# A change to a kernel

A Trainium2 kernel in raw Bass. Each change is traced through the code before it is run; then its result is given, and at the end why.

## The inputs

From the reference program:

~~~python
D_MODEL = 1024
BATCH = 1
SEQ = 256
DEPTH = 2
GRID_W = 64
CTX_LEN = 256
D_MIX = D_MODEL
F_GROUPS = 4
F_GROUP_DIM = 64
F_WIDTH = F_GROUPS * F_GROUP_DIM
MLA_HEADS = 8
QK_NOPE_DIM = 64
QK_ROPE_DIM = 32
V_HEAD_DIM = 64
MLA_WIDTH = MLA_HEADS * V_HEAD_DIM
Q_LORA_RANK = 256
KV_LORA_RANK = 128
CONV_WIDTH = D_MIX - F_WIDTH - MLA_WIDTH
CONV_KERNEL = 31
D_IN = F_WIDTH + Q_LORA_RANK + KV_LORA_RANK + QK_ROPE_DIM + 2 * CONV_WIDTH
SPLITS = (F_WIDTH,
          F_WIDTH + Q_LORA_RANK,
          F_WIDTH + Q_LORA_RANK + KV_LORA_RANK,
          F_WIDTH + Q_LORA_RANK + KV_LORA_RANK + QK_ROPE_DIM)
D_FF = 4 * D_MODEL
N_MOD = 6
ROPE_BASE = 10000.0
ROPE_AXIS_DIM = QK_ROPE_DIM // 2
ATTN_SCALE = (QK_NOPE_DIM + QK_ROPE_DIM) ** -0.5
Q_BLOCK = 128
EPS = 1e-6
DEPTH_2 = 1
N_BRANCH = 3
MIX_W = D_MODEL // 2
RWKV_HEAD = 64
RWKV_HEADS = MIX_W // RWKV_HEAD
RWKV_DECAY_RANK = 64
RWKV_A_RANK = 64
RWKV_G_RANK = 128
RWKV_GN_EPS = RWKV_HEAD * 1e-5
S5_GROUP = 16
def setup_inputs(seed=0):
    out = dict(first_inputs(seed))
    for name, value in second_inputs(seed + 1).items():
        if name != "x":
            out[name + "_2"] = value
    return out
def setup_inputs(seed=0):
    import zlib
    import numpy as np
    out = dict(_drawn_inputs(seed))
    spreads = {}
    factors = {'norm1_g': 3.886,
     'q_norm_g': 8.0,
     'kv_norm_g': 8.0,
     'b_dw': 8.0,
     'conv_ln_g': 4.95,
     'conv_ln_b': 8.0,
     'norm_mix_2': 3.165,
     'rw_w_up_2': 2.75,
     'rw_a0_2': 5.663,
     'rw_k_k_2': 64.0,
     'rw_k_a_2': 7.025,
     'rw_ln_w_2': 37.313,
     'rw_ln_b_2': 41.993,
     's5_a_re_2': 64.0,
     's5_a_im_2': 38.024,
     's5_b_re_2': 52.368,
     's5_b_im_2': 54.104,
     's5_c_re_2': 54.04,
     's5_c_im_2': 52.2,
     's5_log_step_2': 42.744,
     's5_b_glu_2': 64.0,
     'gla_norm_2': 7.646,
     'norm_mem_2': 8.0,
     'norm_xattn_2': 8.0,
     'norm_ffn_2': 17.091,
     'ffn_conv_b_2': 17.455,
     'norm_final_2': 7.968}
    for name, (base, spread) in spreads.items():
        noise = np.random.default_rng([zlib.crc32(name.encode()), seed]).standard_normal(out[name].shape)
        drawn = base * np.exp(spread * noise) if base else spread * noise
        out[name] = __import__('jax').numpy.asarray(drawn.astype(out[name].dtype))
    for name, factor in factors.items():
        out[name] = (out[name] * factor).astype(out[name].dtype)
    return out
~~~

## The kernel

This version passes the check below. Parts that the changes do not touch are left out, as marked.

~~~python
from contextlib import ExitStack
import numpy as np
import concourse.bass as bass
from concourse import mybir
F32 = mybir.dt.float32
ALU = mybir.AluOpType
ACT = mybir.ActivationFunctionType
AX = mybir.AxisListType.X
P = 128
T = 256
D = 1024
KD = D // P
LAYERS = 2
N_MOD = 6 * KD
HEADS, NOPE, ROPE, DV = 8, 64, 32, 64
# ... lines 16 to 25 left out
DFF = 4 * D
ATTN_SCALE = float(NOPE + ROPE) ** -0.5
MIX = 512
RH, RD = 8, 64
CHUNK = 64
NCH = T // CHUNK
# ... lines 32 to 38 left out
TILES_PER_CHUNK = 16
MOD_BLOCKS = N_MOD // 4
MOD_FIRST = 2 * KD // 4
# ... lines 42 to 46 left out
TAPS_EARLY = 46
# ... lines 48 to 57 stand in the diff
        for n in range(cols // P):
            for k in range(rows // P):
                out.append(((name, layer, n, k), array, layer, [(r0 + k * P, P, c0 + n * P, P)]))
    def z_tile(l, n, k):
# ... lines 62 to 69 left out
            return [(k * P, P, F_COLS + (n - 4) * P, P)]
# ... lines 71 to 76 stand in the diff
        for k in range(KD):
# ... lines 78 to 81 left out
    for l in range(LAYERS):
# ... lines 83 to 105 left out
        for n in range(WO_EARLY):
            for k in range(6):
                out.append((("wo", l, n, k), "w_o", l, [(k * P, P, n * P, P)]))
        gemm("pw2", "w_pw2", l, DC, DC)
# ... lines 110 to 117 stand in the diff
        out.append((("gkd", 0, 0, k), "w_in_2", 0, [(k * P, P, GLA0 + 1024, 16)]))
# ... lines 119 to 164 left out
for _n, _l, _c in VECTORS:
# ... lines 166 to 177 stand in the diff
    t["ones"] = np.ones((P, P))
# ... lines 179 to 184 left out
    norm = 1.0 / np.sqrt(T * 64)
    t["cn"] = (np.cos(ang) * norm).reshape(2, P, T).transpose(1, 0, 2).reshape(P, 2 * T)
    t["sn"] = (-np.sin(ang) * norm).reshape(2, P, T).transpose(1, 0, 2).reshape(P, 2 * T)
    pos = np.arange(T)
# ... lines 189 to 191 left out
    rope[64:96, :T] = 1.0
# ... lines 193 to 199 stand in the diff
    t["m_dt"] = (r < c) & (c // 16 == r // 16)
# ... lines 201 to 207 left out
    return np.concatenate([t[n] for n, _ in TABLES], 1).astype(np.float32)
def two_blocks(nc, weights, vectors, table_in, x_in, ctx_in, mem_in, c_in, s5b_in, s5c_in, out):
    stream = weight_stream()
    at = {key: i for i, (key, _, _, _) in enumerate(stream)}
    n_chunks = len(stream) // TILES_PER_CHUNK
    with ExitStack() as ctx:
        def sb(name, shape, dt=F32):
            return ctx.enter_context(nc.sbuf_tensor(name, shape, dt))
        def sem(name):
            return ctx.enter_context(nc.semaphore(name))
        xT = sb("xT", [P, KD, 2 * T])
        hT = sb("hT", [P, KD, 2 * T])
        ring = sb("ring", [P, SLOTS, TILES_PER_CHUNK, P])
        arena = sb("arena", [P, 16, 4 * T])
        aux = sb("aux", [P, 7, 4 * T])
        spare = sb("spare", [P, 4, 4 * T])
        tab = sb("tab", [P, NTAB])
        vec = sb("vec", [P, NCOL])
        modc = sb("modc", [P, LAYERS, N_MOD, 2])
        gain = sb("gain", [P, 2 * LAYERS, KD, 2])
# ... lines 228 to 234 left out
        def table(name):
            a, b = TAB[name]
            return tab[:, a:b]
# ... lines 238 to 242 left out
        flat = arena[:, :, :].rearrange("p a b -> p (a b)")
        hid = flat.rearrange("p (n t) -> p n t", n=DFF // P)
# ... lines 245 to 258 left out
        auxf = aux[:, :, :].rearrange("p a b -> p (a b)")
        sq = auxf[:, 0:4096].rearrange("p (n t) -> p n t", n=8)
# ... lines 261 to 263 left out
        fyT = auxf[:, 5632:6656].rearrange("p (n t) -> p n t", n=2)
# ... lines 265 to 273 stand in the diff
            return spare[:, i, :].rearrange("p (n t) -> p n t", t=T)
        xs = slice(T, 2 * T)
# ... lines 276 to 280 left out
        g_log, g_b = page(7)[:, 0:2, :], page(7)[:, 2:4, :]
# ... lines 282 to 287 left out
        s5b = spare[:, 0, :].rearrange("p (r n c) -> p r n c", r=2, n=S5T)
        s5bb = spare[:, 1, :].rearrange("p (r n c) -> p r n c", r=2, n=S5T)
        s5bt = spare[:, 2, :].rearrange("p (r g m) -> p r g m", r=2, g=4)
        s5c = spare[:, 3, :].rearrange("p (r n c) -> p r n c", r=2, n=S5T)
# ... lines 292 to 296 left out
        r_r, r_k, r_v, r_wg, r_lw, r_a, r_g, r_kk, r_b, r_e, r_at, r_kh, r_rt, r_a2, r_k2, r_bon = [page(i) for i in range(16)]
# ... lines 298 to 321 left out
        landed = [sem(f"slot{s}_landed") for s in range(SLOTS)]
        chunks_used = sem("chunks_used")
        names = ("small_loaded", "x_loaded", "stored", "act_order", "dve_order", "pool_order")
        names += ("silu_c", "squares", "h_ready", "ctx_scaled", "h_ctx_ready", "lora_squares", "cq_ready", "ckv_ready", "kr_turned", "kr_spread",
                  "q_nope", "max_ready", "prob_ready", "sum_ready", "conv_scaled", "conv_done", "conv_centred", "conv_act", "hidden",
# ... lines 327 to 333 stand in the diff
            b, n = plan[key]
            eng.wait_ge(bank_full[b], n)
        def taken(eng, key):
            b, n = plan[key]
            eng.wait_ge(bank_free[b], n)
        def bank(key):
            return ps[:, plan[key][0], :]
        def signaller(eng, order):
            count = {}
            def did(ins, name=None, key=None, wait=True):
                s = bank_free[plan[key][0]] if key is not None else S[name or order]
                at_key = ("bank", plan[key][0]) if key is not None else (name or order)
                ins.then_inc(s, 1)
                if wait:
                    if key is not None:
                        eng.wait_ge(s, plan[key][1])
                    else:
                        count[at_key] = count.get(at_key, 0) + 1
                        eng.wait_ge(s, count[at_key])
                elif key is None:
                    count[at_key] = count.get(at_key, 0) + 1
                return ins
            return did
        def side(l):
            return slice(0, 2 * T) if l == 0 else slice(T, 2 * T)
        def sides(l):
            return (0, 1) if l == 0 else (1,)
# ... lines 361 to 370 left out
        kept_turns = nc.dram_tensor("kept_turns", (P, 4, 2, 4 * T), F32).ap()
# ... lines 372 to 374 left out
        def _(pe):
# ... lines 376 to 379 left out
            def open_bank(key, pool="run"):
                b = pools[pool][turn[pool] % len(pools[pool])]
                turn[pool] += 1
                if uses[b]:
                    pe.wait_ge(bank_free[b], uses[b])
                uses[b] += 1
                plan[key] = (b, uses[b])
                return ps[:, b, :]
            def weight(key, wide=1):
                i = at[key]
                c, j = divmod(i, TILES_PER_CHUNK)
                while state["chunk"] < c:
                    if state["chunk"] >= 0:
                        state["owed"] += 1
                    state["chunk"] += 1
                    n = state["chunk"]
                    pe.wait_ge(landed[n % SLOTS], 16 * (n // SLOTS + 1))
                assert state["chunk"] == c
                if wide > 1:
                    assert j + wide <= TILES_PER_CHUNK
                    return ring[:, c % SLOTS, j:j + wide, :].rearrange("p a b -> p (a b)")
                return ring[:, c % SLOTS, j, :]
            def mm(o_, lhsT, rhs, start=True, stop=True, done=None):
                ins = nc.tensor.matmul(o_, lhsT, rhs, start=start, stop=stop, skip_group_check=True)
                if done is not None:
                    ins.then_inc(bank_full[plan[done][0]], 1)
                elif state["owed"]:
                    ins.then_inc(chunks_used, state["owed"])
                    state["owed"] = 0
            def gemm(name, l, n, K, rhs, o_, key, m=P, ready=None):
                for k in range(K):
                    if ready is not None:
                        ready(k)
                    w = weight((name, l, n, k))
                    mm(o_, w[:, 0:m], rhs(k), k == 0, k == K - 1, key if k == K - 1 else None)
# ... lines 415 to 439 left out
            def norm_stat_step(key, norm, k, s, K=KD):
                if k == 0:
                    open_bank(key, "hold")
                pe.wait_ge(S["squares"], KD * norm + k + 1)
                mm(bank(key)[:, s], ones, sq[:, k, s], k == 0, k == K - 1, key if k == K - 1 else None)
# ... lines 445 to 452 left out
            for l in range(LAYERS):
                s = side(l)
                for i, n in enumerate(Z_ORDER):
                    key = ("z", l, n)
                    sz = slice(0, 2 * T) if n in (2, 3) else s
# ... lines 458 to 464 stand in the diff
                    if l == 0:
# ... lines 466 to 574 left out
                for n in range(2):
                    key = ("pw2", l, n)
                    o_ = open_bank(key)
                    gemm("pw2", l, n, 2, lambda k: cact[:, k, s], o_[:, s], key,
                         ready=lambda k: pe.wait_ge(S["conv_act"], 2 * l + k + 1))
                for n in range(2):
                    taken(pe, ("pw2", l, n))
                for n in range(KD + 2):
                    if n < KD:
# ... lines 584 to 586 left out
                        for k in range(6 if early else 0, KD):
# ... lines 588 to 616 stand in the diff
            def hs(k):
# ... lines 618 to 778 left out
            def product(name, lhs, rhs, needs=()):
                for half in range(2):
                    for nd in needs:
                        taken(pe, (nd, half))
                    blocks((name, half), lhs, rhs, (2 * half, 2 * half + 1))
# ... lines 784 to 924 left out
        def _(act):
# ... lines 926 to 929 left out
            def squares(k, s, src_ready=None):
                if src_ready is not None:
                    taken(act, src_ready)
                did(f(sq[:, k, s], xT[:, k, s], ACT.Square), "squares", wait=False)
# ... lines 934 to 941 left out
            def table_of(func):
                did(f(warm[:, 0:1], eps6, func))
            root(("st", 0), rinv, slice(0, 2 * T), 1.0 / D)
            def mod_rows_out(l, q):
                key = ("modp", l, q)
                finished(act, key)
                did(f(mod_rows[:, q % 2, :], bank(key), ACT.Copy), key=key, wait=False)
            for q in range(MOD_FIRST):
                mod_rows_out(0, q)
            def modulated(norm, l, g, which, s_list):
                for k in range(KD):
                    act.wait_ge(S["scaled"], KD * norm + k + 1)
                    if k == 0:
                        act.wait_ge(S["gains"], norm + 1)
                    for sd in s_list:
# ... lines 957 to 962 stand in the diff
                    root(("st", 2), rinv, slice(0, 2 * T), 1.0 / D)
                if l == 0:
                    modulated(0, 0, 0, 0, (0, 1))
                else:
                    modulated(2, 1, 2, 0, (1,))
                    for k in range(KD):
                        act.wait_ge(S["ctx_scaled"], k + 1)
                        did(f(hT[:, k, 0:T], hT[:, k, 0:T], ACT.Identity, bias=modc[:, 1, k, 0:1], scale=gain[:, 2, k, 0:1]),
                            "h_ctx_ready", wait=False)
# ... lines 972 to 1039 left out
                for k in range(2):
                    act.wait_ge(S["conv_scaled"], 2 * l + k + 1)
                    did(f(cact[:, k, s], conv[:, k, s], ACT.Silu, bias=col("conv_ln_b", l, k),
                          scale=col("conv_ln_g", l, k)), "conv_act")
# ... lines 1044 to 1046 left out
                table_of(ACT.Sqrt)
# ... lines 1048 to 1081 stand in the diff
            def flat2(pg, half):
                return pg[:, 2 * half:2 * half + 2, :].rearrange("p a t -> p (a t)")
            def copied(key, dst, func=ACT.Copy, n=T, m=P, wait=False, **kw):
                finished(act, key)
                did(f(dst, bank(key)[0:m, 0:n], func, **kw), key=key, wait=wait)
# ... lines 1087 to 1168 left out
            def product(name, dst):
                for half in range(2):
                    copied((name, half), flat2(dst, half), n=512)
# ... lines 1172 to 1240 left out
        def _(pool):
            did = signaller(pool, "pool_order")
            for l in range(LAYERS):
# ... lines 1244 to 1247 left out
                for t in range(len(todo)):
                    nk = key_tiles(todo[t][2]) * P
# ... lines 1250 to 1263 stand in the diff
                        S[f"s5_back{g % 2}"], 16)
            for i in range(2):
                pool.wait_ge(S[f"s5_spilled{i}"], 32)
# ... lines 1267 to 1296 left out
        def _(dve):
# ... lines 1298 to 1310 left out
            def scaled(norm, s, key, name="scaled"):
                taken(dve, key)
                did(v.reciprocal(rinv[:, s], rinv[:, s]))
                for k in range(KD):
                    did(v.tensor_tensor(hT[:, k, s], xT[:, k, s], rinv[:, s], ALU.mult), name, wait=False)
# ... lines 1316 to 1322 stand in the diff
                did(ts(q[2], q[2], 1.0 / (2 * np.pi), None, ALU.mult))
# ... lines 1324 to 1342 left out
                did(tt(q[12], q[9], ar, ALU.mult))
# ... lines 1344 to 1379 stand in the diff
            for l in range(LAYERS):
# ... lines 1381 to 1460 left out
                taken(dve, ("cvar", l))
# ... lines 1462 to 1469 stand in the diff
                            ss = slice(sd * T, (sd + 1) * T)
                            ins = v.scalar_tensor_tensor(xT[:, n, ss], bank(key)[:, ss],
                                                         modc[:, l, gate + n, sd:sd + 1], xT[:, n, ss], ALU.mult, ALU.add)
                            did(ins, key=key if sd == 1 else None, wait=False)
                residual("wo", 2 * KD)
# ... lines 1475 to 1483 stand in the diff
                return pg[:, 2 * half:2 * half + 2, :].rearrange("p a t -> p (a t)")
# ... lines 1485 to 1491 left out
            for k in range(KD):
                did(stt(hT[:, k, xs], xT[:, k, xs], both[:, k:k + 1], rinv2[:, 0:T], ALU.mult, ALU.mult), "h2_ready", wait=False)
# ... lines 1494 to 1517 left out
            did(stt(g_tmp[:, :, :], g_log[:, :, :], -1.0, g_log[:, :, :], ALU.mult, ALU.max), "gla_dve")
# ... lines 1519 to 1526 stand in the diff
# ... lines 1527 to 1610 left out
            for n in range(4):
                did(stt(r_bon[:, n, :], r_r[:, n, :], col("rw_r_k_2", 0, n), r_k[:, n, :], ALU.mult, ALU.mult),
# ... lines 1613 to 1620 stand in the diff
                recip(flat2(r_e, half))
# ... lines 1622 to 1752 left out
            for k in range(KD):
                did(stt(xT[:, k, xs], xT[:, k, xs], col("norm_final_2", 0, k), rinv[:, xs], ALU.mult, ALU.mult), "result",
                    wait=False)
        @block.sync
# ... lines 1757 to 1763 stand in the diff
            for c in range(n_first):
                sp.dma_start(ring[:, c, :, :], weights[c, :, :, :]).then_inc(landed[c], 16)
            with sp.Fori(1, n_chunks // SLOTS) as i:
                for c in range(SLOTS):
                    sp.wait_ge(chunks_used, i * SLOTS + (c - SLOTS + 1))
                    sp.dma_start(ring[:, c, :, :], weights[i * SLOTS + c, :, :, :]).then_inc(landed[c], 16)
            sp.wait_ge(S["result"], KD)
            sp.dma_start(out, xT[:, :, T:2 * T]).then_inc(S["stored"], 16)
            sp.wait_ge(S["stored"], 16)
# ... lines 1773 to 1776 left out
    for key, array, layer, pieces in weight_stream():
# ... lines 1778 to 1784 left out
        parts, width = [], 0
# ... lines 1786 to 1823 left out
    for name, order in (("s5_b_re_2", (0, 1, 2)), ("s5_b_im_2", (0, 1, 2)), ("s5_c_re_2", (0, 2, 1)), ("s5_c_im_2", (0, 2, 1))):
# ... lines 1825 to 1833 left out
    out = nc.dram_tensor("result", (P, KD, T), F32, kind="ExternalOutput").ap()
# ... lines 1835 to 1839 left out
~~~

## The check

Each version is built for the chip and then run in the instruction-level simulator with its race detector on. The run must end, and the outputs must be finite and agree with the reference within bounds. A version can fail by a data race, a semaphore race, a deadlock, NaN or inf, wrong values, a read of memory that it has not written, or a refusal by the build. The simulator fills memory that was never written with NaN and refuses most reads of bytes that still belong to an earlier tile.

## Change 1, to the kernel above

~~~diff
--- before.py
+++ after.py
@@ -48,10 +48,24 @@
 BRANCH_ORDER = [(n, b) for n in range(3) for b in (1, 2)] + [(n, 0) for n in range(3)]
 BRANCH_ORDER += [(n, b) for n in range(3, D // 128) for b in (1, 2, 0)]
 LAG = 3
-SLOTS = 5
+SLOTS = 4
 ROUND = 12582912.0
 TWO_PI = 6.2831850
 DECAY = float(np.exp(-0.5))
+PAIRS1 = DFF // P // 2
+PAIRS2 = KD // 2
+PRODUCTS = (("a11", "b11"), ("a12", "b21"), ("s4", "b22"), ("s1", "t1"), ("s3", "t3"), ("s2", "t2"), ("a22", "t4"))
+PLACE = {"p1": 0, "p2": 1, "p3": 2, "p5": 3, "p7": 4, "p6": 5, "p4": 6}
+ROLES = {"a11": 0, "a12": 1, "s1": 2, "a22": 3}
+SUMS = {"s2": 0, "s3": 1, "s4": 2}
+def mlp_order(l):
+    halves = 2 if l == 0 else 1
+    per = PAIRS1 // halves
+    out = []
+    for hf in range(halves):
+        out += [("m1", hf, p, 0, 1) for p in range(hf * per, hf * per + per)]
+        out += [("m2", hf, p, g, per // 4) for p in range(PAIRS2) for g in range(per // 4)]
+    return out
 def weight_stream():
     out = []
     def gemm(name, array, layer, rows, cols, n_tiles=None, r0=0, c0=0):
@@ -71,6 +85,9 @@
         return [(k * P, P, A_COLS + (n - 6) * P, P)]
     def aligned():
         while len(out) % 4:
+            out.append((("pad", len(out)), None, 0, []))
+    def whole():
+        while len(out) % TILES_PER_CHUNK:
             out.append((("pad", len(out)), None, 0, []))
     def mod(l, q):
         aligned()
@@ -110,8 +127,16 @@
         for n in range(KD):
             for k in range(6 if n < WO_EARLY else 0, KD):
                 out.append((("wo", l, n, k), "w_o", l, [(k * P, P, n * P, P)]))
-        gemm("mlp1", "w_mlp1", l, D, DFF)
-        gemm("mlp2", "w_mlp2", l, DFF, D)
+        whole()
+        for what, hf, p, g, n in mlp_order(l):
+            for role in range(4):
+                for j in range(4):
+                    c = 2 * p + role // 2
+                    if what == "m1":
+                        r, array = j + 4 * (role % 2), "w_mlp1"
+                    else:
+                        r, array = 2 * (4 * (n * hf + g) + j) + role % 2, "w_mlp2"
+                    out.append(((what, l, hf, p, g, role, j), array, l, [(r * P, P, c * P, P)]))
     gemm("glain", "w_in_2", 0, D, 1024, c0=GLA0)
     gemm("glago", "w_in_2", 0, D, MIX, c0=GLA0 + 1024 + 16)
     for k in range(KD):
@@ -166,12 +191,13 @@
     COL[_n, _l or 0] = NCOL
     NCOL += _c
 TABLES = [("ident", P), ("ones", P), ("headones", P), ("dft", 2 * P), ("cn", 2 * T), ("sn", 2 * T), ("rope", 2 * T),
-          ("scan", 4 * T), ("eye", 64), ("m_d", 64), ("m_dt", 64), ("m_o", 64), ("m_lt", 64), ("m_le", 64),
-          ("pos", T), ("pick", 2), ("quarter", 1), ("eps6", 1), ("eps12", 1), ("epsgn", 1), ("eps5", 1)]
+          ("scan", T), ("eye", 64), ("m_d", 64), ("m_dt", 64), ("m_o", 64), ("m_lt", 64), ("m_le", 64),
+          ("pick", 2), ("quarter", 1), ("eps6", 1), ("eps12", 1), ("epsgn", 1), ("eps5", 1), ("pos", T)]
 TAB, NTAB = {}, 0
 for _n, _c in TABLES:
     TAB[_n] = (NTAB, NTAB + _c)
     NTAB += _c
+NTAB -= T
 def tables():
     t = {}
     t["ident"] = np.eye(P)
@@ -193,7 +219,7 @@
     rope[64:96, T:] = np.concatenate([np.cos(ang), np.cos(ang)], 0)
     rope[96:128, T:] = np.concatenate([-np.sin(ang), np.sin(ang)], 0)
     t["rope"] = rope
-    t["scan"] = np.broadcast_to((np.arange(4 * T) % CHUNK != 0).astype(float), (P, 4 * T))
+    t["scan"] = np.broadcast_to((np.arange(T) % CHUNK != 0).astype(float), (P, T))
     r, c = (np.arange(P) % 64)[:, None], np.arange(64)[None, :]
     t["eye"] = (r == c)
     t["m_d"] = (c < r) & (c // 16 == r // 16)
@@ -265,9 +291,45 @@
         mod_rows = fyT
         roped = auxf[:, 6656:7168]
         small2 = sb("small2", [P, 20, 16])
+        sums = sb("sums", [P, 2, 3, 512])
         pend = sb("pend", [P, 4, NCH])
         gend = sb("gend", [P, 2, NCH])
         raw = sb("raw", [P, 2, T + 1])
+        rawf = raw[:, :, :].rearrange("p a t -> p (a t)")
+        quads = [(l,) + step for l in range(LAYERS) for step in mlp_order(l)]
+        quad_chunk = [at[(what, l, hf, p, g, 0, 0)] // TILES_PER_CHUNK for l, what, hf, p, g, _ in quads]
+        quad_first = {(l, hf, what, p, g): n for n, (l, what, hf, p, g, _) in enumerate(quads)}
+        def width(l):
+            return T if l == 0 else T // 2
+        def half_a(l):
+            return slice(0, T) if l == 0 else slice(T, T + P)
+        def half_b(l):
+            return slice(T, 2 * T) if l == 0 else slice(T + P, 2 * T)
+        def h_form(l, f):
+            if l == 0:
+                return spare[:, f, :].rearrange("p (j t) -> p j t", t=T)
+            return hT[:, 2 * f:2 * f + 2, 0:T].rearrange("p a (b t) -> p a b t", t=P)
+        def h_form_tile(l, f, j):
+            if l == 0:
+                return spare[:, f, j * T:(j + 1) * T]
+            return hT[:, 2 * f + j // 2, (j % 2) * P:(j % 2) * P + P]
+        def h_quarter(l, i, tokens):
+            a = hT[:, 4 * i:4 * i + 4, tokens]
+            return a if l == 0 else a.rearrange("p (a b) t -> p a b t", b=2)
+        def hid_tile(l, n):
+            w = 2 * width(l)
+            return flat[:, n * w:(n + 1) * w]
+        def hid_form(l, f, kp):
+            w = width(l)
+            o_ = 8 * T * 2 * 2 + (4 * kp + f) * w
+            return flat[:, o_:o_ + w]
+        def scratch(l, i):
+            w = width(l)
+            if l == 0:
+                return auxf[:, 4096 + i * w:4096 + (i + 1) * w]
+            if i < 4:
+                return rawf[:, i * w:(i + 1) * w]
+            return auxf[:, 6144 + (i - 4) * w:6144 + (i - 3) * w]
         def page(i):
             return arena[:, i, :].rearrange("p (n t) -> p n t", t=T)
         def spage(i):
@@ -327,7 +389,7 @@
                   "x1_square", "x1_root", "h2_ready", "s5_loaded", "mem_loaded", "mem_squares", "mem_ready", "mem_kept", "mem_back", "scaled",
                   "gla_dve", "gla_act", "gla_done", "s5_act", "s5_dve", "s5_turn", "s5_tabs", "s5_scanned", "s5_states", "s5_states_v", "s5_spilled0", "s5_spilled1", "s5_back0", "s5_back1",
                   "s5_gelu", "y_s5_ready", "rw_shifted", "rw_squash", "rw_dve", "rw_act", "y_rw_ready", "merged",
-                  "xmax", "xprob", "fconv", "fsilu", "fgate", "gains", "conv_first", "result")
+                  "pos_loaded", "h_half", "h_forms", "quad_sums", "first_product", "hid_forms", "x_next", "xmax", "xprob", "fconv", "fsilu", "fgate", "gains", "conv_first", "result")
         S = {n: sem(n) for n in names}
         plan = {}
         def finished(eng, key):
@@ -458,7 +520,7 @@
                     o_ = open_bank(key)
                     def ready(k, i=i, n=n, l=l):
                         if i == 0:
-                            pe.wait_ge(S["h_ready"], KD * 2 * l + k + 1)
+                            pe.wait_ge(S["h_ready"], KD * l + k + 1)
                         if n == 2 and l == 1:
                             pe.wait_ge(S["h_ctx_ready"], k + 1)
                     gemm("z", l, n, KD, lambda k: hT[:, k, sz], o_[:, sz], key, ready=ready)
@@ -588,29 +650,64 @@
                             mm(o_[:, s], weight(("wo", l, n, k)), hT[:, k, s], k == 0, k == KD - 1, key if k == KD - 1 else None)
                     if n >= 2:
                         norm_stat_step(("st", 2 * l + 1), 2 * l + 1, n - 2, s)
-                for n in range(DFF // P):
-                    key = ("m1", l, n)
-                    o_ = open_bank(key)
-                    def ready(k, n=n, l=l):
+                per = PAIRS1 // (2 if l == 0 else 1)
+                last_half = 1 if l == 0 else 0
+                def h_act(form, j, first, l=l):
+                    if form == "b11":
+                        if first:
+                            pe.wait_ge(S["h_half"], (16 if l else 0) + j + 1)
+                        return hT[:, j, half_a(l)]
+                    if form in ("b21", "b22"):
+                        if first:
+                            pe.wait_ge(S["h_half"], (16 if l else 0) + (8 if form == "b22" and l == 0 else 4) + j + 1)
+                        return hT[:, 4 + j, half_a(l) if form == "b21" else half_b(l)]
+                    f = ("t1", "t3", "t2", "t4").index(form)
+                    if first and j == 0:
+                        pe.wait_ge(S["h_forms"], 4 * l + f + 1)
+                    return h_form_tile(l, f, j)
+                def hid_act(form, kp, hf, first, l=l):
+                    w = width(l)
+                    done = PAIRS1 * l + per * hf + kp + 1
+                    if form in ("b11", "b21", "b22"):
+                        if first and form == "b11":
+                            pe.wait_ge(S["hidden"], done)
+                        o_ = hid_tile(l, 2 * kp + (form != "b11"))
+                        return o_[:, w:2 * w] if form == "b22" else o_[:, 0:w]
+                    if first and form == "t1":
+                        pe.wait_ge(S["hid_forms"], done)
+                    return hid_form(l, ("t1", "t3", "t2", "t4").index(form), kp)
+                def stat_of_x(n, l=l):
+                    if l == 0:
+                        norm_stat_step(("st", 2), 2, n, slice(0, 2 * T))
+                    else:
                         if n == 0:
-                            pe.wait_ge(S["h_ready"], KD * (2 * l + 1) + k + 1)
-                    gemm("mlp1", l, n, KD, lambda k: hT[:, k, s], o_[:, s], key, ready=ready)
-                for n in range(KD + 2):
-                    if n < KD:
-                        key = ("m2", l, n)
-                        o_ = open_bank(key)
-                        def ready(k, n=n, l=l):
-                            if n == 0:
-                                pe.wait_ge(S["hidden"], DFF // P * l + k + 1)
-                        gemm("mlp2", l, n, DFF // P, lambda k: hid[:, k, s], o_[:, s], key, ready=ready)
-                    if n >= 2 and l == 0:
-                        norm_stat_step(("st", 2), 2, n - 2, slice(0, 2 * T))
-                    if n >= 2 and l == 1:
-                        k = n - 2
-                        if k == 0:
                             open_bank(("st", 4), "hold")
-                        pe.wait_ge(S["squares"], KD * 4 + 2 * k + 2)
-                        mm(bank(("st", 4)), ones, sq[:, k, :], k == 0, k == KD - 1, ("st", 4) if k == KD - 1 else None)
+                        pe.wait_ge(S["squares"], KD * 4 + 2 * n + 2)
+                        mm(bank(("st", 4)), ones, sq[:, n, :], n == 0, n == KD - 1, ("st", 4) if n == KD - 1 else None)
+                for what, hf, p, g, groups in mlp_order(l):
+                    n_quad = quad_first[l, hf, what, p, g]
+                    w = width(l)
+                    for i, (wf, af) in enumerate(PRODUCTS):
+                        b, o = divmod(i * w, 512)
+                        key = (what, l, hf, p, b)
+                        if g == 0 and o == 0:
+                            open_bank(key)
+                        closes = g == groups - 1 and (o + w == 512 or i == 6)
+                        for j in range(4):
+                            rhs = h_act(af, j, hf == 0 and p == 0) if what == "m1" else hid_act(af, 4 * g + j, hf, p == 0)
+                            if wf in ROLES:
+                                lhsT = weight((what, l, hf, p, g, ROLES[wf], j))
+                            else:
+                                lhsT = sums[:, n_quad % 2, SUMS[wf], j * P:(j + 1) * P]
+                            if i == 2 and j == 0:
+                                pe.wait_ge(S["quad_sums"], n_quad + 1)
+                            mm(bank(key)[:, o:o + w], lhsT, rhs, g == 0 and o == 0 and j == 0, g == groups - 1 and j == 3,
+                               key if closes and j == 3 else None)
+                    if what == "m2" and hf == last_half and g == 0 and p:
+                        stat_of_x(2 * p - 2)
+                        stat_of_x(2 * p - 1)
+                stat_of_x(KD - 2)
+                stat_of_x(KD - 1)
             pools["run"].append(7)
             gate_list = iter([("gateA", n, n) for n in range(14)] + [("gateB", n, 14 + n) for n in range(4)]
                              + [("gateC", n, 18 + n) for n in range(6)])
@@ -957,6 +1054,20 @@
                         o_ = hT[:, k, sd * T:(sd + 1) * T]
                         did(f(o_, o_, ACT.Identity, bias=modc[:, l, which + k, sd:sd + 1], scale=gain[:, g, k, sd:sd + 1]),
                             "h_ready" if sd == 1 else None, wait=False)
+            def modulated_halves(l):
+                norm = 2 * l + 1
+                act.wait_ge(S["gains"], norm + 1)
+                order = [(k, 0) for k in range(KD)] + [(k, 1) for k in (4, 5, 6, 7, 0, 1, 2, 3)] if l == 0 else [(k, 1) for k in range(KD)]
+                for k, sd in order:
+                    act.wait_ge(S["scaled"], KD * norm + k + 1)
+                    o_ = hT[:, k, sd * T:(sd + 1) * T]
+                    did(f(o_, o_, ACT.Identity, bias=modc[:, l, 3 * KD + k, sd:sd + 1], scale=gain[:, norm, k, sd:sd + 1]),
+                        "h_half", wait=False)
+            def first_product(l, what, hf, p):
+                key = (what, l, hf, p, 0)
+                finished(act, key)
+                w = width(l)
+                did(f(scratch(l, 3), bank(key)[:, 0:w], ACT.Copy), "first_product", wait=False)
             for l in range(LAYERS):
                 s = side(l)
                 if l == 1:
@@ -1048,34 +1159,52 @@
                 for n in range(KD):
                     squares(n, s, ("wo", l, n))
                 root(("st", 2 * l + 1), rinv, s, 1.0 / D)
-                modulated(2 * l + 1, l, 2 * l + 1, 3 * KD, sides(l))
-                if l == LAYERS - 1:
+                modulated_halves(l)
+                if l == 0:
                     did(f(small2[:, 0, :], cols("s5_log_step_2", 0, S5T), ACT.Exp), "s5_act")
                     act.wait_ge(S["s5_dve"], 1)
                     did(f(small2[:, 1, :], small2[:, 13, :], ACT.Exp))
                     act.wait_ge(S["s5_dve"], 2)
                     did(f(small2[:, 5, :], small2[:, 4, :], ACT.Sin, scale=TWO_PI))
                     did(f(small2[:, 7, :], small2[:, 6, :], ACT.Sin, scale=TWO_PI, bias=table("quarter")), "s5_act")
-                for n in range(DFF // P):
-                    finished(act, ("m1", l, n))
-                    did(f(hid[:, n, s], bank(("m1", l, n))[:, s], ACT.Relu), key=("m1", l, n), wait=False)
-                    if l == LAYERS - 1 and n % 6 == 5 and n // 6 < 4:
-                        g = n // 6
-                        act.wait_ge(S["s5_turn"], g + 1)
-                        if g >= 2:
-                            act.wait_ge(S[f"s5_spilled{g % 2}"], 16)
-                        did(f(aux[:, 3 + 2 * (g % 2), :], aux[:, 0, :], ACT.Sin, scale=TWO_PI))
-                        did(f(aux[:, 2 + 2 * (g % 2), :], aux[:, 1, :], ACT.Sin, scale=TWO_PI, bias=table("quarter")), "s5_tabs")
-                        act.dma_start(kept_turns[:, g, :, :], aux[:, 2 + 2 * (g % 2):4 + 2 * (g % 2), :]).then_inc(
-                            S[f"s5_spilled{g % 2}"], 16)
-                if l == LAYERS - 1:
-                    for i in range(2):
-                        act.wait_ge(S[f"s5_spilled{i}"], 32)
-                table_of(ACT.Sqrt)
-                for n in range(KD):
-                    squares(n, slice(0, 2 * T) if l == 0 else s, ("m2", l, n))
+                last_bank = 3 if l == 0 else 1
+                def relu_squared(hf, p, l=l):
+                    q = p - hf * (PAIRS1 // 2)
+                    two = flat[:, q * 4 * width(l):(q + 1) * 4 * width(l)]
+                    taken(act, ("m1", l, hf, p, last_bank))
+                    did(f(two, two, ACT.Relu))
+                    did(f(two, two, ACT.Square), "hidden", wait=False)
+                def squares_of_x(n, l=l):
+                    act.wait_ge(S["x_next"], 2 * KD * l + (KD if l == 0 else 0) + n + 1)
+                    squares(n, slice(0, 2 * T) if l == 0 else side(l))
                     if l == 1:
                         did(f(sq[:, n, 0:T], xT[:, n, xs], ACT.Square, scale=col("final_norm_g", 0, n)), "squares", wait=False)
+                before = None
+                for what, hf, p, g, groups in mlp_order(l):
+                    if g < groups - 1:
+                        continue
+                    if before is not None and before[0] == "m1":
+                        relu_squared(*before[1:])
+                    if l == 0 and what == "m2" and hf == 0:
+                        act.wait_ge(S["s5_turn"], p + 1)
+                        if p:
+                            act.wait_ge(S[f"s5_spilled{(p - 1) % 2}"], 16 * ((p - 1) // 2 + 1))
+                        did(f(aux[:, 3, :], aux[:, 0, :], ACT.Sin, scale=TWO_PI))
+                        did(f(aux[:, 2, :], aux[:, 1, :], ACT.Sin, scale=TWO_PI, bias=table("quarter")), "s5_tabs")
+                        act.dma_start(kept_turns[:, p, :, :], aux[:, 2:4, :]).then_inc(S[f"s5_spilled{p % 2}"], 16)
+                    first_product(l, what, hf, p)
+                    if before is not None and before[0] == "m2" and hf == (1 if l == 0 else 0) and what == "m2":
+                        squares_of_x(2 * p - 2)
+                        squares_of_x(2 * p - 1)
+                    if l == 0 and what == "m2" and hf == 1 and p == 0:
+                        for i in range(2):
+                            act.wait_ge(S[f"s5_spilled{i}"], 32)
+                        table_of(ACT.Sqrt)
+                    if l == 1 and what == "m2" and p == 0:
+                        table_of(ACT.Sqrt)
+                    before = (what, hf, p)
+                squares_of_x(KD - 2)
+                squares_of_x(KD - 1)
             def rooted(key, dst, scale, eps, n=2 * T):
                 finished(act, key)
                 did(f(dst, bank(key)[:, 0:n], ACT.Sqrt, bias=table(eps), scale=scale), key=key)
@@ -1250,14 +1379,25 @@
                     pool.wait_ge(S["sum_ready"], len(steps(0)) * l + t + 1)
                     did(nc.gpsimd.tensor_scalar(prob[:, t % 4, 0:nk], prob[:, t % 4, 0:nk], small[:, 3, t:t + 1], None,
                                                 ALU.mult), "prob_ready", wait=False)
+                if l == 0:
+                    finished(pool, ("pv", 0, HEADS // 2 - 1))
+                    pool.dma_start(auxf[:, 6656:6656 + T], table_in[:, NTAB:NTAB + T]).then_inc(S["pos_loaded"], 16)
                 if l == LAYERS - 1:
                     finished(pool, ("pv", 1, HEADS // 2 - 1))
                     pool.dma_start(spare[:, 0, :], s5b_in).then_inc(S["s5_loaded"], 16)
                     pool.dma_start(spare[:, 3, :], s5c_in).then_inc(S["s5_loaded"], 16)
-                for n in range(DFF // P):
-                    taken(pool, ("m1", l, n))
-                    did(nc.gpsimd.tensor_tensor(hid[:, n, s], hid[:, n, s], hid[:, n, s], ALU.mult), "hidden", wait=False)
-            finished(pool, ("m2", 1, KD - 1))
+                per = PAIRS1 // (2 if l == 0 else 1)
+                for p in range(PAIRS1):
+                    w, kp = width(l), p % per
+                    pool.wait_ge(S["hidden"], PAIRS1 * l + p + 1)
+                    b11, b12 = hid_tile(l, 2 * kp)[:, 0:w], hid_tile(l, 2 * kp)[:, w:2 * w]
+                    b21, b22 = hid_tile(l, 2 * kp + 1)[:, 0:w], hid_tile(l, 2 * kp + 1)[:, w:2 * w]
+                    t1, t3, t2, t4 = (hid_form(l, f, kp) for f in range(4))
+                    did(nc.gpsimd.tensor_tensor(t1, b12, b11, ALU.subtract))
+                    did(nc.gpsimd.tensor_tensor(t3, b22, b12, ALU.subtract), wait=False)
+                    did(nc.gpsimd.tensor_tensor(t2, b22, t1, ALU.subtract))
+                    did(nc.gpsimd.tensor_tensor(t4, b21, t2, ALU.subtract), "hid_forms", wait=False)
+            finished(pool, ("m2", 1, 0, PAIRS2 - 1, 1))
             def turns_back(g):
                 for i in range(2):
                     pool.dma_start(s5_cs[g % 2][i], kept_turns[:, g, i, :].rearrange("p (n t) -> p n t", t=T)).then_inc(
@@ -1316,7 +1456,7 @@
             q = [small2[:, i, :] for i in range(20)]
             ar, ai = cols("s5_a_re_2", 0, S5T), cols("s5_a_im_2", 0, S5T)
             tt, ts, stt = v.tensor_tensor, v.tensor_scalar, v.scalar_tensor_tensor
-            def s5_parameters():
+            def s5_numbers():
                 dve.wait_ge(S["s5_act"], 1)
                 did(tt(q[2], q[0], ai, ALU.mult))
                 did(tt(q[13], q[0], ar, ALU.mult), "s5_dve")
@@ -1344,36 +1484,41 @@
                 did(tt(q[14], q[8], ai, ALU.mult))
                 did(tt(q[12], q[12], q[14], ALU.subtract))
                 did(tt(q[12], q[12], q[10], ALU.mult))
-                def turns(g):
-                    if g:
-                        dve.wait_ge(S["s5_tabs"], g)
-                    pos = table("pos").unsqueeze(1).to_broadcast([P, 4, T])
-                    hi = q[15][:, 4 * g:4 * g + 4].unsqueeze(2).to_broadcast([P, 4, T])
-                    lo = q[16][:, 4 * g:4 * g + 4].unsqueeze(2).to_broadcast([P, 4, T])
-                    a, r = (aux[:, i, :].rearrange("p (n t) -> p n t", t=T) for i in range(2))
-                    did(tt(a, pos, hi, ALU.mult))
-                    did(ts(r, a, ROUND, -ROUND, ALU.add, ALU.add))
-                    did(tt(a, a, r, ALU.subtract))
-                    did(tt(r, pos, lo, ALU.mult))
-                    did(tt(a, a, r, ALU.add))
-                    did(ts(r, a, ROUND, -ROUND, ALU.add, ALU.add))
-                    did(tt(a, a, r, ALU.subtract))
-                    did(stt(r, a, -1.0, a, ALU.mult, ALU.min), "s5_turn")
-                for g in range(4):
-                    turns(g)
-                dve.wait_ge(S["s5_loaded"], 32)
-                w_re, w_im = aux[:, 6, 0:512], aux[:, 6, 512:1024]
+            def turns(g):
+                if g:
+                    dve.wait_ge(S["s5_tabs"], g)
+                else:
+                    dve.wait_ge(S["pos_loaded"], 16)
+                pos = auxf[:, 6656:6656 + T].unsqueeze(1).to_broadcast([P, 4, T])
+                hi = q[15][:, 4 * g:4 * g + 4].unsqueeze(2).to_broadcast([P, 4, T])
+                lo = q[16][:, 4 * g:4 * g + 4].unsqueeze(2).to_broadcast([P, 4, T])
+                a, r = (aux[:, i, :].rearrange("p (n t) -> p n t", t=T) for i in range(2))
+                did(tt(a, pos, hi, ALU.mult))
+                did(ts(r, a, ROUND, -ROUND, ALU.add, ALU.add))
+                did(tt(a, a, r, ALU.subtract))
+                did(tt(r, pos, lo, ALU.mult))
+                did(tt(a, a, r, ALU.add))
+                did(ts(r, a, ROUND, -ROUND, ALU.add, ALU.add))
+                did(tt(a, a, r, ALU.subtract))
+                did(stt(r, a, -1.0, a, ALU.mult, ALU.min), "s5_turn")
+            def s5_inputs(part):
+                w_re, w_im = aux[:, 5, 0:512], aux[:, 5, 512:1024]
                 w_re = w_re.rearrange("p (n c) -> p n c", n=S5T)
                 w_im = w_im.rearrange("p (n c) -> p n c", n=S5T)
                 f_re = q[11].unsqueeze(2).to_broadcast([P, S5T, 32])
                 f_im = q[12].unsqueeze(2).to_broadcast([P, S5T, 32])
-                did(tt(w_re, s5b[:, 0, :, :], f_re, ALU.mult))
-                did(tt(w_im, s5b[:, 1, :, :], f_im, ALU.mult))
-                did(tt(s5bb[:, 0, :, :], w_re, w_im, ALU.subtract))
-                did(tt(w_re, s5b[:, 1, :, :], f_re, ALU.mult))
-                did(tt(w_im, s5b[:, 0, :, :], f_im, ALU.mult))
-                did(tt(s5bb[:, 1, :, :], w_re, w_im, ALU.add), "s5_dve")
-                did(ts(s5c[:, 1, :, :], s5c[:, 1, :, :], -1.0, None, ALU.mult), "s5_dve")
+                if part == 0:
+                    dve.wait_ge(S["s5_loaded"], 32)
+                    did(tt(w_re, s5b[:, 0, :, :], f_re, ALU.mult))
+                    did(tt(w_im, s5b[:, 1, :, :], f_im, ALU.mult))
+                    did(tt(s5bb[:, 0, :, :], w_re, w_im, ALU.subtract))
+                elif part == 1:
+                    did(tt(w_re, s5b[:, 1, :, :], f_re, ALU.mult))
+                    did(tt(w_im, s5b[:, 0, :, :], f_im, ALU.mult))
+                    did(tt(s5bb[:, 1, :, :], w_re, w_im, ALU.add), "s5_dve")
+                else:
+                    did(ts(s5c[:, 1, :, :], s5c[:, 1, :, :], -1.0, None, ALU.mult), "s5_dve")
+            quad_done = [0]
             did(v.memset(cs[:, :, 2:32], 0.0), "silu_c")
             scaled(0, slice(0, 2 * T), ("st", 0))
             mods(0, 0, 0, 4 * MOD_FIRST)
@@ -1462,8 +1607,58 @@
                 did(v.reciprocal(rinv2[:, s], rinv2[:, s]))
                 for k in range(2):
                     did(v.tensor_tensor(conv[:, k, s], conv[:, k, s], rinv2[:, s], ALU.mult), "conv_scaled")
+                def weight_sums(n):
+                    c, b = quad_chunk[n], n % 2
+                    dve.wait_ge(landed[c % SLOTS], 16 * (c // SLOTS + 1))
+                    if n >= 2:
+                        dve.wait_ge(chunks_used, quad_chunk[n - 2] + 1)
+                    a11, a12, a21, a22 = (ring[:, c % SLOTS, 4 * i:4 * i + 4, :].rearrange("p a b -> p (a b)") for i in range(4))
+                    s2, s3, s4 = (sums[:, b, i, :] for i in range(3))
+                    did(tt(s3, a11, a21, ALU.subtract))
+                    did(tt(a21, a21, a22, ALU.add))
+                    did(tt(s2, a21, a11, ALU.subtract))
+                    did(tt(s4, a12, s2, ALU.subtract), "quad_sums", wait=False)
+                def combined(l, what, hf, p):
+                    w = width(l)
+                    quad_done[0] += 1
+                    def product(name):
+                        b, o = divmod(PLACE[name] * w, 512)
+                        return bank((what, l, hf, p, b))[:, o:o + w]
+                    def of(name):
+                        return (what, l, hf, p, PLACE[name] * w // 512)
+                    if what == "m1":
+                        q = p - hf * (PAIRS1 // 2)
+                        c11, c12 = hid_tile(l, 2 * q)[:, 0:w], hid_tile(l, 2 * q)[:, w:2 * w]
+                        c21, c22 = hid_tile(l, 2 * q + 1)[:, 0:w], hid_tile(l, 2 * q + 1)[:, w:2 * w]
+                    else:
+                        c11, c12, c21, c22 = (scratch(l, 4 + i) for i in range(4))
+                    u2, u3, u4, p1 = (scratch(l, i) for i in range(4))
+                    dve.wait_ge(S["first_product"], quad_done[0])
+                    did(tt(c11, p1, product("p2"), ALU.add), key=of("p2") if l == 0 else None)
+                    finished(dve, of("p6"))
+                    did(tt(u2, p1, product("p6"), ALU.add))
+                    did(tt(u3, u2, product("p7"), ALU.add), key=of("p7") if l == 0 else None)
+                    did(tt(u4, u2, product("p5"), ALU.add))
+                    did(tt(c12, u4, product("p3"), ALU.add))
+                    did(tt(c22, u3, product("p5"), ALU.add), key=of("p5"))
+                    finished(dve, of("p4"))
+                    did(tt(c21, u3, product("p4"), ALU.add), key=of("p4"))
+                    if what == "m2":
+                        for i in range(2):
+                            n = 2 * p + i
+                            if l == 0:
+                                for sd in range(2):
+                                    ss = slice(sd * T, (sd + 1) * T)
+                                    did(stt(xT[:, n, ss], scratch(l, 4 + 2 * i + sd), modc[:, l, 5 * KD + n, sd:sd + 1], xT[:, n, ss],
+                                            ALU.mult, ALU.add), "x_next" if sd else None, wait=False)
+                            else:
+                                c_ = auxf[:, 6144 + 2 * i * w:6144 + 2 * (i + 1) * w]
+                                did(stt(xT[:, n, xs], c_, modc[:, l, 5 * KD + n, 1:2], xT[:, n, xs], ALU.mult, ALU.add), "x_next",
+                                    wait=False)
                 def residual(name, gate):
                     for n in range(KD):
+                        if n >= KD - 2:
+                            weight_sums(quad_first[l, 0, "m1", 0, 0] + n - (KD - 2))
                         key = (name, l, n)
                         finished(dve, key)
                         for sd in sides(l):
@@ -1475,9 +1670,27 @@
                 if l == 1:
                     gains(1, 4 * KD, "norm2_g", 3)
                 scaled(2 * l + 1, s, ("st", 2 * l + 1))
-                if l == LAYERS - 1:
-                    s5_parameters()
-                residual("m2", 5 * KD)
+                dve.wait_ge(S["h_half"], 16 if l == 0 else 16 + KD)
+                b11, b12 = h_quarter(l, 0, half_a(l)), h_quarter(l, 0, half_b(l))
+                b21, b22 = h_quarter(l, 1, half_a(l)), h_quarter(l, 1, half_b(l))
+                t1, t3, t2, t4 = (h_form(l, i) for i in range(4))
+                did(tt(t1, b12, b11, ALU.subtract), "h_forms")
+                did(tt(t3, b22, b12, ALU.subtract), "h_forms")
+                did(tt(t2, b22, t1, ALU.subtract), "h_forms")
+                did(tt(t4, b21, t2, ALU.subtract), "h_forms")
+                if l == 0:
+                    s5_numbers()
+                first = quad_first[l, 0, "m1", 0, 0]
+                end = first + len(mlp_order(l))
+                for n, (what, hf, p, g, groups) in enumerate(mlp_order(l), first):
+                    if g == groups - 1:
+                        combined(l, what, hf, p)
+                    if n + 2 < end:
+                        weight_sums(n + 2)
+                    if l == 0 and what == "m2" and hf == 0 and g == 0:
+                        turns(p)
+                    if l == 1 and what == "m2" and p == 0 and g < 3:
+                        s5_inputs(g)
             def recip(a):
                 did(v.reciprocal(a, a))
             def flat2(pg, half):
@@ -1519,8 +1732,9 @@
             did(ts(g_b[:, :, :], g_log[:, :, :], 0.0, None, ALU.min))
             dve.wait_ge(S["gla_act"], 1)
             did(tt(g_log[:, :, :], g_b[:, :, :], g_tmp[:, :, :], ALU.subtract))
-            did(v.tensor_tensor_scan(g_b[:, :, :].rearrange("p a t -> p (a t)"), table("scan")[:, 0:2 * T],
-                                     g_log[:, :, :].rearrange("p a t -> p (a t)"), 0.0, ALU.mult, ALU.add), "gla_dve")
+            for n in range(2):
+                did(v.tensor_tensor_scan(g_b[:, n, :], table("scan"), g_log[:, n, :], 0.0, ALU.mult, ALU.add),
+                    "gla_dve" if n else None)
             dve.wait_ge(S["gla_act"], 2)
             did(v.tensor_copy(gend[:, :, :], g_log[:, :, :].rearrange("p i (c t) -> p i c t", t=CHUNK)[:, :, :, CHUNK - 1]))
             for n in range(4):
@@ -1613,8 +1827,9 @@
                     "rw_dve" if n == 3 else None)
             for half in range(2):
                 finished(dve, ("kks", half))
-            did(v.tensor_tensor_scan(r_b[:, :, :].rearrange("p a t -> p (a t)"), table("scan"),
-                                     r_lw[:, :, :].rearrange("p a t -> p (a t)"), 0.0, ALU.mult, ALU.add), "rw_dve")
+            for n in range(4):
+                did(v.tensor_tensor_scan(r_b[:, n, :], table("scan"), r_lw[:, n, :], 0.0, ALU.mult, ALU.add),
+                    "rw_dve" if n == 3 else None)
             did(tt(r_a2[:, :, :], r_b[:, :, :], r_lw[:, :, :], ALU.subtract), "rw_dve")
             for half in range(2):
                 taken(dve, ("kks", half))
@@ -1757,7 +1972,7 @@
         def _(sp):
             sp.dma_start(xT[:, :, 0:T], ctx_in).then_inc(S["x_loaded"], 16)
             sp.dma_start(xT[:, :, T:2 * T], x_in).then_inc(S["x_loaded"], 16)
-            sp.dma_start(tab[:, :], table_in).then_inc(S["small_loaded"], 16)
+            sp.dma_start(tab[:, :], table_in[:, 0:NTAB]).then_inc(S["small_loaded"], 16)
             sp.dma_start(vec[:, :], vectors).then_inc(S["small_loaded"], 16)
             sp.dma_start(cs_raw[:, :, :], c_in).then_inc(S["small_loaded"], 16)
             n_first = min(SLOTS, n_chunks)
~~~

### Trace

1. Hunks in diff order.
- Constants: `SLOTS` 5→4; `PRODUCTS`, `PLACE`, `ROLES`, `SUMS`, `mlp_order`.
- Weight stream: `whole()` pads to 16 tiles, then one 16-tile chunk per quad replaces `mlp1`/`mlp2`.
- Tables: `scan` 4T→T, `pos` moved last and out of `tab`.
- Memory: new `sums` [P,2,3,512]; views over `spare`, `hT`, `flat`, `auxf`, `raw`.
- Semaphores: `pos_loaded`, `h_half`, `h_forms`, `quad_sums`, `first_product`, `hid_forms`, `x_next`.
- PE: `h_ready` count `KD * l`; seven products per quad into 4 banks (l=0) or 2 (l=1); `stat_of_x`.
- ACT: `modulated_halves`, `first_product`, `relu_squared`, `squares_of_x`, S5 sine tables moved to layer 0.
- Pool: `pos` load, hidden combinations. DVE: `weight_sums`, `combined`, `h_forms`, `turns`, `s5_inputs`, split scans. SP: shorter table load.

2. Algebra. s3=a11-a21, s1=a21+a22, s2=s1-a11, s4=a12-s2; t1=b12-b11, t3=b22-b12, t2=b22-t1, t4=b21-t2. The outputs are c11=p1+p2, u2=p1+p6, u3=u2+p7, c12=u2+p5+p3, c22=u3+p5, c21=u3+p4. With t4 negated from the usual form, `+p4` has the right sign. `PRODUCTS` order p1,p2,p3,p5,p7,p6,p4 matches `PLACE`. Role 0/1 is output tile 2p with low/high contraction tiles, and role 2/3 is 2p+1. For m2 the row is 2*(4*(n*hf+g)+j)+role%2; at l=0, hf=1, g=0, j=0 that is tile 16, the first hidden tile of pair 8. Consistent.

3. Space. `sums` adds 2*3*512*4 = 12288 bytes. One ring slot removes 16*128*4 = 8192; `scan` removes 768*4 = 3072; `pos` removes 1024. The net is zero bytes, so the printed allocations do not grow.

4. PSUM layout. For l=0, w=256 gives banks 0,0,1,1,2,2,3; for l=1, w=128 gives four products in bank 0 and three in bank 1. The start flag is `g == 0 and o == 0 and j == 0`. The Trainium skill's PSUM page says such a matmul clears the written bits of the whole bank on the quadrants it writes, so the other products in the bank, started without the flag, overwrite first and add afterwards. Releases at l=0: bank 0 by `of("p2")`, 2 by `of("p7")`, 1 by `of("p5")`, 3 by `of("p4")`, each after its last DVE reader. At l=1 only `p5` (bank 0) and `p4` (bank 1) release. ACT's read of p1 precedes both through `dve.wait_ge(S["first_product"], quad_done[0])`. One release per opening. Whether the "run" pool has at least four banks is in left-out lines.

5. Does DVE overwrite ring weights that PE still needs? Only a21 is changed, and its first PE use is product i=3, after `pe.wait_ge(S["quad_sums"], n_quad + 1)` at i=2. Buffer `sums[n%2]` is rewritten after `chunks_used >= quad_chunk[n-2] + 1`, an increment on a matmul after quad n-2. With 4 slots, chunk c+2 loads once `chunks_used` reaches c-1, already reached when quad c starts. No cycle here.

6. Hidden storage. At l=0 sixteen tiles of 512 floats fill 0..8191 and forms fill 8192..16383, exactly the arena. At l=1 32 tiles of 256 and 64 forms of 128 give the same end. ACT raises `hidden` once per pair; PE expects 16*l + per*hf + kp + 1: 1 at the start, 9 at l=0 hf=1, 32 at the end. Pool's t2 wait covers the unwaited t3, since `did` counts both in `pool_order`. `hid_forms` closes the reads before the tiles are rewritten in half 1, because PE waits for it before the m2 products.

7. Input halves. `modulated_halves(0)` raises 16: k=0..7 side 0, then 4..7 side 1, then 0..3 side 1. PE's b22 waits 8+j+1, matching k=4+j side 1. DVE forms wait for all 16; at l=1 the wait is 24. `h_ready` now rises only 8 per layer, matching `KD * l + k + 1`.

8. Tables in layer 0. `turns(p)` uses aux pages 0,1 and ACT pages 2,3, over `sq`. It runs on m2 half 0; the squares for `st` 2 come in half 1, after `s5_spilled` 32 on both. DVE issues `turns(p)` at g=0, before `combined` at g=1, and ACT waits `s5_turn` p+1 before `first_product`. `turns(1)` needs `s5_tabs` 1, signalled at p=0. This closes.

9. Statistics overlap, PE side. For l=0, per=8, so m2 groups = 8//4 = 2 and the order is p=0 g=0, p=0 g=1, p=1 g=0, p=1 g=1. In half 1, after the products of p=1 g=0, `if what == "m2" and hf == last_half and g == 0 and p:` calls `stat_of_x(0)`, hence `norm_stat_step(("st", 2), 2, 0, ...)`, which executes `pe.wait_ge(S["squares"], 17)`. Norms 0 and 1 supply 16. Does ACT supply the 17th without anything further from PE?

10. ACT side. `if g < groups - 1: continue` skips g=0. At p=0 g=1, `before` is an m1 step, so `squares_of_x` is not called. At p=1 g=1 ACT first runs `first_product(0, "m2", 1, 1)`, whose `finished(act, key)` waits for the bank-0 full count of key ("m2",0,1,1,0). Only afterwards come `squares_of_x(0)` and `squares_of_x(1)`.

11. Who raises that full count? `closes = g == groups - 1 and (o + w == 512 or i == 6)` is false for every product at g=0. The increment belongs to product i=1, j=3 of p=1 g=1, which PE issues after the wait in step 9. Could an earlier increment satisfy it? `plan[key]` carries `uses[b]`, and every prior key of that bank increments once, so the count is one short. PE waits for ACT's square 17 and ACT waits for PE's p=1 g=1: a closed cycle. DVE cannot break it: `combined` for p=0 gives `x_next` 9 and 10 at most, but ACT is not yet at that wait.

12. Layer 1 has the same shape: groups = 4, stat at p=1 g=0 waits for squares 34, while ACT's `first_product` at p=1 needs g=3. It would stall too, but layer 0 comes first.

13. Remaining places. The scans split per 256 columns restart at a multiple of 64, where the mask is 0 anyway, so the values stay. `pos` lands before `turns(0)` through `pos_loaded` 16. `s5_inputs` waits `s5_loaded` 32 at l=1.

14. Weighing. The weight sums, PSUM reuse and hidden storage close on printed waits. The pool size is unseen, and too few banks would also be a stall. The cycle of steps 9 to 11 holds on every schedule, because both queues issue in program order. The forecast is a hang in layer 0, second half of m2, pair 1.

Verdict before the run: it deadlocks (chance of passing: 4 in 100).

### Result

The version failed with a data race.

~~~text
RaceCondition: Single-core race (core 0)
WRITE(aux) without proper synchronization with prior op READ(aux) which is DVE instruction #459, but this WRITE is only synchronized with DVE instructions through #458.
Prior Instruction I-10313 : DVE TensorTensor wait:S[first_product]>=12 out=[dt.float32@aux_set+5120:[[7168, 128], [1, 256]]] in=[dt.float32@aux_set+4864:[[7168, 128], [1, 256]], dt.float32@ps_set+768:[[4096, 128], [1, 256]]] op=AluOpType.add  update:S[bank1_free]++1
Current Instruction I-7817 : ACT Activation wait:S[bank0_full]>=37 out=[dt.float32@aux_set+4864:[[7168, 128], [1, 256]]] in=[dt.float32@ps_set:[[4096, 128], [1, 256]], 0, 1, 0] func=ActivationFunctionType.Copy  update:S[first_product]++1
~~~

## Trying a fix

The message: ACT's I-7817, `first_product`, writes aux+4864 (4096 + 3 * 256, `scratch(0, 3)`) while DVE's I-10313 may still read p1 there. That DVE read waits `first_product` 12, eight m1 pairs plus four m2 pairs: pair 3 of m2's first half. The next ACT write belongs to m1 pair 8. After m1, `relu_squared` waits for DVE; within m2's first half, `s5_turn` does; at this boundary nothing does. Pairs 1 to 3 of layer 0's second m2 half and of layer 1's m2 lack the wait too on ACT, since `squares_of_x` follows the write; that order also closes the deadlock of steps 9 to 12. The repair needs `x_next` 8 at the boundary and the squares before the write: their `x_next` waits already cover `combined`.

~~~diff
--- before.py
+++ after.py
@@ -1193,8 +1193,10 @@
                         did(f(aux[:, 2, :], aux[:, 1, :], ACT.Sin, scale=TWO_PI, bias=table("quarter")), "s5_tabs")
                         act.dma_start(kept_turns[:, p, :, :], aux[:, 2:4, :]).then_inc(S[f"s5_spilled{p % 2}"], 16)
-                    first_product(l, what, hf, p)
+                    if before is not None and before[0] == "m2" and what == "m1":
+                        act.wait_ge(S["x_next"], KD)
                     if before is not None and before[0] == "m2" and hf == (1 if l == 0 else 0) and what == "m2":
                         squares_of_x(2 * p - 2)
                         squares_of_x(2 * p - 1)
+                    first_product(l, what, hf, p)
                     if l == 0 and what == "m2" and hf == 1 and p == 0:
                         for i in range(2):
~~~

`x_next` reaches 8 only after DVE's waited reads of p1 for pair 3. In the last m2 half the squares need only the previous pair's `combined`, whose first product ACT has already copied, so PE's statistics wait can end and the cycle opens. No count or space changes. The remaining risk is layer 1, which the run had not reached: reuse of `raw`, `aux` and `spare` against left-out lines could hide a second race. A pass is more likely than not. Chance of passing: 66 in 100.

The patched version passed the check.

The run met neither the race nor the forecast deadlock; no chip ran it, and neither of the two edits was tested alone. The cause's "and of layer 1's m2 lack the wait too" overstates: there `quad_sums` for g=1, raised after the previous `combined`, already orders the copy, and in layer 0's second m2 half PE's `bank_free` waits at g=0 do. The patch cures the fault. At the boundary its wait also covers the previous pair's `xT` updates, which follow the last read of p1; between the last m2 pairs, issuing the squares before the copy is also what opens the cycle.

## Why change 1 failed

The rule, from the message and the code: a write to a reused buffer must be ordered after the buffer's last reader on another engine, by a direct wait or through another engine's wait; here the wait on the source bank gave no such order, because PE could fill that bank before DVE had read p1. Before the change no such buffer stood here: ACT wrote Relu from PSUM into `hid`, and the DVE residual read its bank directly. The Trainium skill's overview says engines run in parallel, ordered only by semaphores, so a chip could also lose p1.

The trace in hindsight. Step 4 followed `first_product` only as a reader of its PSUM bank and never asked who still reads its destination, `scratch(l, 3)`. Step 8 met the same call, saw the `s5_turn` wait before it, and closed without noting that `if l == 0 and what == "m2" and hf == 0:` leaves out the following m1 pair. Listing the waits before each `first_product` by the kind of `before` would have shown the gap. Step 14 therefore ranked first a fault that lies later in the schedule.

The cycle of steps 9 to 12 follows from the printed code, but no run showed it, since the race stopped the simulation in an earlier pair. The patched version does not have it, because `squares_of_x` now precedes `first_product`.

To carry over. When one engine fills a single unbuffered scratch slice for another each trip, check every kind of transition between trips, m2 to m1 included, for an order after the last reader of the slice. A wait on the source bank gives it only where the engine that fills the bank is that reader itself or is already ordered after it, as PE is through `quad_sums` in layer 1's m2.
